# A change to a kernel

A Trainium2 kernel in raw Bass. Each change is traced through the code before it is run; then its result is given, and at the end why.

## The inputs

From the reference program:

~~~python
D_MODEL = 1024
BATCH = 1
SEQ = 256
DEPTH = 2
N_A_LAYERS = DEPTH // 2
N_B_LAYERS = DEPTH - N_A_LAYERS
PLE_DIM = 256
DN_ALPHA = (2.0 * DEPTH) ** 0.25
DN_BETA = (8.0 * DEPTH) ** -0.25
NORM_EPS = 1e-5
ML_HEADS = 8
ML_QK_DIM = D_MODEL // (2 * ML_HEADS)
ML_V_DIM = D_MODEL // ML_HEADS
ML_CHUNK = 64
ML_Q_END = ML_HEADS * ML_QK_DIM
ML_K_END = 2 * ML_HEADS * ML_QK_DIM
ML_V_END = ML_K_END + ML_HEADS * ML_V_DIM
ML_I_END = ML_V_END + ML_HEADS
ML_F_END = ML_I_END + ML_HEADS
ML_IN_COLS = ML_F_END + D_MODEL
MLA_HEADS = 8
MLA_NOPE_DIM = 128
MLA_ROPE_DIM = 64
MLA_V_DIM = 128
MLA_KV_RANK = 256
MLA_Q_RANK = 384
ROPE_THETA = 10000.0
ATTN_BLOCK = 128
PEER_HEADS = 8
PEER_N_KEYS = 128
PEER_N_EXPERTS = PEER_N_KEYS * PEER_N_KEYS
PEER_KEY_DIM = 256
PEER_HALF = PEER_KEY_DIM // 2
PEER_TOPK = 16
PEER_BLOCK = 128
DEPTH_2 = 1
RET_HEADS = 4
RET_QK_DIM = 128
RET_V_DIM = 256
RET_CHUNK = 128
RET_QK_W = RET_HEADS * RET_QK_DIM
RET_V_W = RET_HEADS * RET_V_DIM
def setup_inputs(seed=0):
    out = dict(first_inputs(seed))
    for name, value in second_inputs(seed + 1).items():
        if name != "x":
            out[name + "_2"] = value
    return out
def setup_inputs(seed=0):
    import zlib
    import numpy as np
    out = dict(_drawn_inputs(seed))
    spreads = {}
    factors = {'kv_norm_g': 4.924, 'b_q_norm_g': 6.532, 'na_rel_bias_2': 8.0, 'ffn2_post_norm_2': 3.654}
    for name, (base, spread) in spreads.items():
        noise = np.random.default_rng([zlib.crc32(name.encode()), seed]).standard_normal(out[name].shape)
        drawn = base * np.exp(spread * noise) if base else spread * noise
        out[name] = __import__('jax').numpy.asarray(drawn.astype(out[name].dtype))
    for name, factor in factors.items():
        out[name] = (out[name] * factor).astype(out[name].dtype)
    return out
~~~

## The kernel

This version passes the check below. Parts that the changes do not touch are left out, as marked.

~~~python
from contextlib import ExitStack
import numpy as np
import concourse.bass as bass
from concourse import mybir
P = 128
D = 1024
T = 256
TB = T // P
KC = D // P
RING = 4
BODY = 8
F32 = mybir.dt.float32
# ... lines 13 to 20 left out
LAYERS = 2
# ... lines 22 to 35 left out
LATENTS = KV_RANK + ROPE + Q_RANK
MLA_SCALE = (128 + 64) ** -0.5
TOPK = 16
EXPERT_TILES = 128
GROUP = 4
GROUPS = T // GROUP
LOOPED_U = 48
# ... lines 43 to 51 stand in the diff
PEER_TILES = [("wq", 16), ("keys", 2), ("u", EXPERT_TILES), ("v", EXPERT_TILES), ("ple_proj", 2), ("ple_gate", 8)]
STREAM = (
    [("a_qk", 8), ("a_v", 8), ("a_og", 8), ("a_out", 8)]
    + [(f"{n}0", k) for n, k in PEER_TILES]
    + [("kv_q_down", 8), ("uq_rope", 3), ("up_k", 2), ("up_v", 2), ("uq_nope", 3), ("b_out", 8)]
    + [(f"{n}1", k) for n, k in PEER_TILES]
    + [("ffn1_in", 2 * FF_TILES), ("ffn1_out", FF_TILES)]
# ... lines 59 to 66 left out
def starts(items):
    out, at = {}, 0
    for name, n in items:
        out[name] = at
        at += n
    return out
# ... lines 73 to 89 left out
def u_slot(layer, j):
    return SLOT[f"u{layer}"] + j + min(max(j - FIRST_GROUP, 0), GROUPS)
def group_slot(layer, n):
    return u_slot(layer, FIRST_GROUP + n) + 1
def tiles_with_gates(layer, j):
    return (EXPERT_TILES - FIRST_GROUP - 1) * layer + j - FIRST_GROUP
def gated_before(j):
    return GROUP * min(max(j - FIRST_GROUP, 0), GROUPS)
# ... lines 98 to 110 left out
TILE = starts(STREAM)
SPLIT_STAGES = {"a_qk", "a_v", "a_og", "a_out", "b_out", "wq0", "u0", "v0", "ple_gate0", "kv_q_down", "wq1", "u1", "v1", "ple_gate1", "ffn1_in", "ffn1_out",
                "rqk", "rv", "rg", "nqk", "nv", "g_ret", "g_na", "ret_out", "mix_out", "ffn2_in", "ffn2_out"}
# ... lines 114 to 120 stand in the diff
    for name, n in STREAM:
        for j in range(n if name in SPLIT_STAGES else 0):
            k = int(low_on_pool(name, j))
            done[k] += 1
            out.append((k, done[k]))
# ... lines 126 to 131 stand in the diff
def program(nc, a, out):
    with ExitStack() as ctx:
        def sbuf(name, shape, dt=F32):
            return ctx.enter_context(nc.sbuf_tensor(name, shape, dt))
        def sem(name):
            return ctx.enter_context(nc.semaphore(name))
# ... lines 138 to 140 left out
        big = sbuf("big", [P, EXPERT_TILES * T])
# ... lines 142 to 149 stand in the diff
        iota = sbuf("iota", [P, P])
        zeros = sbuf("zeros", [P, 512], BF16)
# ... lines 152 to 156 left out
        def shaped(v, *shape):
            if len(shape) == 1:
                return v
            names = "abcd"[:len(shape)]
            return v.rearrange(f"p ({' '.join(names)}) -> p {' '.join(names)}",
                               **{k: s for k, s in zip(names, shape)})
        def buf(at, *shape):
            return shaped(big[:, at:at + int(np.prod(shape))], *shape)
        BK = 2048
        acc = ps[:, 0:4, :]
        def acc_rows(tb):
            return ps[:, 2 * tb:2 * tb + 2, :].rearrange("p a b -> p (a b)")
        def bank(s):
            return ps[:, 4 + s % 4, :]
# ... lines 171 to 177 left out
        def gelu_of(j):
# ... lines 179 to 184 stand in the diff
        firsts = shaped(ps[:, 2, :], TB, 2 * H8, TOPK)
# ... lines 186 to 190 left out
        def expert_rows(j, turns):
            at = turns * (BODY * T) + j * T
# ... lines 193 to 198 stand in the diff
        xt_split = sem("xt_split")
# ... lines 200 to 203 left out
        tiles_begun = sem("tiles_begun")
        slot_full = [sem(f"slot_full{i}") for i in range(4)]
        slot_moved = [sem(f"slot_moved{i}") for i in range(4)]
# ... lines 207 to 250 left out
        gelu_ready = sem("gelu_ready")
        gates_kept = sem("gates_kept")
        tiles_gated = sem("tiles_gated")
        inner_step = sem("inner_step")
        decay_wanted = sem("decay_wanted")
        stored = sem("stored")
        def tile_here(pe, i, turns=0):
# ... lines 258 to 260 left out
        def tall(i):
            return ring[:, i % RING, :].rearrange("p (k n) -> p k n", k=KC)
# ... lines 263 to 270 stand in the diff
            i = TILE[name] + j
            tile_here(act, i, turns * (BODY // RING))
            part_free(act, i, turns)
            nc.scalar.copy(part(w_hi, i)[:, used(name)], tile(i)[:, used(name)]).then_inc(tiles_hi, 1)
        def low_here(eng, n, turns=0):
            on, count = LOW[n]
            eng.wait_ge(tiles_low[on], turns * BODY + count)
        def take_low(eng, name, j, turns=0):
            i, n = TILE[name] + j, SPLIT[name] + j
            eng.wait_ge(tiles_hi, turns * BODY + n + 1)
            at = used(name)
            eng.tensor_tensor(part(w_lo, i)[:, at], tile(i)[:, at], part(w_hi, i)[:, at], ALU.subtract
                              ).then_inc(tiles_low[LOW[n][0]], 1)
        def slot_free(pe, s, turns=0):
            if s >= 4:
                pe.wait_ge(slot_moved[s % 4], turns + s // 4)
        def slot_here(eng, s, turns=0):
            eng.wait_ge(slot_full[s % 4], turns + s // 4 + 1)
        def moved(eng, s, n=1):
            for k in range(max(s, s + n - 4), s + n):
                eng.wait_ge(slot_moved[k % 4], k // 4 + 1)
        def full(ins, s):
            return ins.then_inc(slot_full[s % 4], 1)
        def free(ins, s):
            return ins.then_inc(slot_moved[s % 4], 1)
        def acc_here(eng, name, tb=TB - 1):
            eng.wait_ge(acc_full, TB * ACC[name] + tb + 1)
        def acc_gone(eng, name):
            eng.wait_ge(acc_moved, TB * ACC[name] + TB)
# ... lines 300 to 312 left out
        AFTER_PEER = ["kv_q_down", "ffn1_in"]
# ... lines 314 to 329 left out
        peer_q = big[:, 112 * T:128 * T].rearrange("p (j t) -> p j t", t=T)
# ... lines 331 to 350 left out
        act_hi = nc.alloc_sbuf_tensor_at("act_hi", [P, FF_TILES, T], F32R, offset=big_at)
# ... lines 352 to 357 stand in the diff
        rqk = buf(0, TB, 2 * RET_H, 2, 64)
# ... lines 359 to 362 left out
        na_qk = buf(7 * BK, KC, T)
# ... lines 364 to 381 left out
        merged = buf(0, TB, D)
# ... lines 383 to 389 left out
        def _(sp):
            def load(name, w, j):
                i = TILE[name] + j
                if i >= RING:
# ... lines 394 to 396 left out
                    else:
                        sp.wait_ge(tiles_begun, i - RING + 2)
                sp.dma_start(tile(i)[:, 0:w.shape[2]], w[j]).then_inc(tile_landed[i % RING], 16)
            def stream(name, w):
                n, j = w.shape[0], 0
# ... lines 402 to 408 stand in the diff
                            low_here(sp, SPLIT[name] + BODY + j - RING, turns - 1)
# ... lines 410 to 421 left out
        def _(pool):
# ... lines 423 to 425 left out
            def load_rows(k, wait=None):
                if k:
                    pool.wait_ge(rows_used, k)
                if wait:
                    pool.wait_ge(*wait)
                for r in range(ROW_SETS[k]):
                    pool.dma_start(rows[:, r, :], a[f"rows{k}"][r:r + 1, :].to_broadcast([P, D])).then_inc(rows_in, 16)
            def load_p(layer):
                moved(pool, group_slot(layer, GROUPS - 1))
                pool.dma_start(pT, a[f"p{layer}"]).then_inc(p_in, 16)
            def experts(layer):
# ... lines 437 to 442 left out
                for j in range(LOOPED_U, EXPERT_TILES):
# ... lines 444 to 448 left out
                    if 0 <= n < GROUPS:
                        if n >= 2:
                            pool.wait_ge(place_rows, GROUPS * layer + n - 1)
                        of = slots[:, GROUP * n:GROUP * n + GROUP]
                        nc.gpsimd.tensor_tensor(distance[:, n % 2], iota[:, None, :].to_broadcast([P, GROUP, P]),
# ... lines 454 to 467 stand in the diff
# ... lines 468 to 470 left out
            for dst, name in ((ret_cos, "ret_cos"), (ret_sin, "ret_sin"), (na_colmask, "na_colmask"),
# ... lines 472 to 478 stand in the diff
            def begins_tile(mm):
                mm.then_inc(tiles_begun, 1)
# ... lines 481 to 495 left out
            def hi_here(name, j, turns=0):
# ... lines 497 to 502 stand in the diff
                slot_free(pe, s, turns * 2)
                hi, lo = (part(t, i).rearrange("p (k n) -> p k n", k=KC) for t in (w_hi, w_lo))
                for k in range(KC):
                    mm = nc.tensor.matmul(bank(s)[:, 0:T], hi[:, k, :], x_hi[:, k, :], start=(k == 0), stop=False)
                    if k == 0:
                        begins_tile(mm)
                    nc.tensor.matmul(bank(s)[:, 0:T], hi[:, k, :], x_lo[:, k, :], start=False, stop=False)
                lo_here(name, j, turns)
                for k in range(KC):
                    mm = nc.tensor.matmul(bank(s)[:, 0:T], lo[:, k, :], x_hi[:, k, :],
                                          start=False, stop=(k == KC - 1))
                full(mm, s)
            def split_wide(name, j, xs, k, first, last, turns=0, width=D, per_tile=1):
# ... lines 516 to 518 left out
                for tbs in ((0,), (1,)) if first or last else ((0, 1),):
                    if first:
                        acc_free(pe, name, tbs[0])
                    for n, (x, w) in enumerate(((xs[0], w_hi), (xs[1], w_hi), (xs[0], w_lo))):
                        if w is w_lo:
                            lo_here(name, j, turns)
                        for c in range(per_tile):
                            for tb in tbs:
                                for f, cnt in halves:
# ... lines 528 to 533 left out
                                    if n == c == tb == f == 0:
# ... lines 535 to 549 stand in the diff
# ... lines 550 to 552 left out
                    for c in range(2):
                        for tb in range(TB):
                            at = (2 * q + c) * P
# ... lines 556 to 565 stand in the diff
# ... lines 566 to 606 left out
            for h in range(H8):
# ... lines 608 to 616 left out
# ... lines 617 to 629 stand in the diff
# ... lines 630 to 654 left out
                def gate_group(n):
                    s = group_slot(layer, n)
                    slot_free(pe, s)
                    pe.wait_ge(gate_rows, GROUPS * layer + n + 1)
                    pe.wait_ge(place_rows, GROUPS * layer + n + 1)
                    for t in range(GROUP):
                        mm = nc.tensor.matmul(bank(s)[:, t * P:(t + 1) * P], place[:, n % 2, t],
# ... lines 662 to 668 stand in the diff
                    nc.tensor.matmul(acc[:, b, :], zeros[:, 0:P], zeros[:], start=True, stop=False)
                with pe.Fori(0, EXPERT_TILES // BODY, 1) as turns:
                    for j in range(BODY):
                        pe.wait_ge(staged, turns * BODY + (EXPERT_TILES * layer + j + 1))
# ... lines 673 to 677 left out
# ... lines 678 to 689 stand in the diff
# ... lines 690 to 750 left out
            for h in range(H8):
# ... lines 752 to 767 left out
                full(nc.tensor.matmul(bank(s)[:, P:T], mla_v[:, 1, h * P:(h + 1) * P], mla_pT[:, h % 2, T:T + P],
# ... lines 769 to 794 stand in the diff
# ... lines 795 to 837 left out
            for h in range(RET_H):
# ... lines 839 to 845 left out
                for tb in range(TB):
                    for m in range(TB):
                        at = m * T + tb * P
                        mm = nc.tensor.matmul(bank(s)[:, tb * T:(tb + 1) * T], ret_p[:, h % 2, at:at + P],
# ... lines 850 to 865 stand in the diff
# ... lines 866 to 897 left out
            def highs(name, first, last, following=None):
                for j in range(first, last):
                    take_high(act, name, j)
                if following:
                    take_high(act, following, 0)
            def split_from_slots(name, dst, n, first=1, following=None):
                for j in range(first, n + 2):
                    if j < n:
                        take_high(act, name, j)
                    elif j == n and following:
                        take_high(act, following, 0)
                    if j >= 2:
# ... lines 910 to 915 stand in the diff
# ... lines 916 to 959 left out
            for h in range(H8):
# ... lines 961 to 966 stand in the diff
            from_acc("a_og", lambda tb: ml_sig[:, tb, :], ACT.Sigmoid)
# ... lines 968 to 981 stand in the diff
                        for g in range(2):
                            s = SLOT[f"scores{layer}"] + 4 * half + 2 * tb + g
                            slot_here(act, s)
# ... lines 985 to 1002 stand in the diff
# ... lines 1003 to 1022 left out
# ... lines 1023 to 1029 stand in the diff
                    if 0 <= n - 2 < GROUPS:
                        keep_gates(n - 2)
                    if 0 <= n + 1 < GROUPS:
# ... lines 1033 to 1039 stand in the diff
                act.wait_ge(tiles_gated, tiles_with_gates(layer, EXPERT_TILES - 2))
# ... lines 1041 to 1046 left out
                act.wait_ge(tiles_gated, tiles_with_gates(layer, EXPERT_TILES - 1))
                for j in range(EXPERT_TILES - BODY + 1, EXPERT_TILES):
# ... lines 1049 to 1056 stand in the diff
                from_acc(f"ple_gate{layer}", lambda tb: ple_sig[:, tb, :], ACT.Sigmoid)
            peer(0)
            act.wait_ge(turn_ready, 2 * TURN["x1"] + 2)
# ... lines 1060 to 1120 left out
            for h in range(H8):
# ... lines 1122 to 1125 left out
                    exponents("mla", 0, h + 1, mla_p, ((0, P), (P, P + T)), MLA_SCALE)
# ... lines 1127 to 1132 stand in the diff
                for tb in range(TB):
# ... lines 1134 to 1137 left out
                act.sem_inc(sums_ready, 1)
# ... lines 1139 to 1156 stand in the diff
            def post_norm(name):
# ... lines 1158 to 1174 left out
            highs("rv", 1, 8, following="rg")
# ... lines 1176 to 1182 stand in the diff
            def na_out(h):
# ... lines 1184 to 1202 left out
            for h in range(RET_H):
# ... lines 1204 to 1217 left out
                act.sem_inc(slot_moved[s % 4], 1)
            act.sem_inc(sums_ready, 1)
# ... lines 1220 to 1228 stand in the diff
            rms_of(lambda tb: (x_rows, TB + tb + 1), lambda tb: X[:, tb, :])
# ... lines 1230 to 1234 left out
        def _(dve):
# ... lines 1236 to 1290 left out
            def lows(name, first, last, following=None):
                for j in range(first, last):
# ... lines 1293 to 1298 stand in the diff
            def acc_moved_up_to(name, tb):
# ... lines 1300 to 1422 left out
            def gated_heads(tb, features):
                for h in range(features.start // P, features.stop // P):
                    k = H8 * tb + h
# ... lines 1426 to 1432 stand in the diff
# ... lines 1433 to 1486 left out
            def gates_from_exps(layer):
# ... lines 1488 to 1494 left out
# ... lines 1495 to 1503 stand in the diff
                dve.wait_ge(routes_here, layer + 1)
                V.tensor_copy(slots, routes[:, 0, T:2 * T]).then_inc(routes_turned, 1)
                def rows_of(n):
                    if n >= 2:
                        slot_here(dve, group_slot(layer, n - 2))
                    tokens = slice(GROUP * n, GROUP * n + GROUP)
                    over = lambda v: v[:, :, None].to_broadcast([P, GROUP, P])
                    tt(gated_rows[:, n % 2], iota[:, None, :].to_broadcast([P, GROUP, P]),
                       over(routes[:, 0, tokens]), ALU.is_equal)
                    wait()
                    V.tensor_tensor(gated_rows[:, n % 2], gated_rows[:, n % 2], over(routes[:, 1, tokens]), ALU.mult
                                    ).then_inc(gate_rows, 1)
                def apply_gates(n):
                    s = group_slot(layer, n)
                    dve.wait_ge(gates_kept, GROUPS * layer + n + 1)
                    tiles = slice(0, FIRST_GROUP + n + 1)
# ... lines 1520 to 1525 stand in the diff
                    h = expert_rows(j, 0)[:, 0:done]
                    V.tensor_tensor(h, gelu_of(j)[:, 0:done], h, ALU.mult).then_inc(tiles_gated, 1)
                for j in range(FIRST_GROUP, EXPERT_TILES):
                    n = j - FIRST_GROUP
                    if not low_on_pool(f"u{layer}", j):
# ... lines 1531 to 1543 stand in the diff
                                    ALU.subtract).then_inc(staged, 1)
# ... lines 1545 to 1550 left out
                for j in range(EXPERT_TILES - BODY + 1, EXPERT_TILES):
                    take_low(dve, f"v{layer}", j)
# ... lines 1553 to 1561 stand in the diff
# ... lines 1562 to 1668 left out
# ... lines 1669 to 1697 stand in the diff
            post_norm("ffn1_out", 0.5)
# ... lines 1699 to 1719 left out
# ... lines 1720 to 1726 stand in the diff
# ... lines 1727 to 1754 left out
            for h in range(RET_H):
# ... lines 1756 to 1765 left out
                dve.sem_inc(slot_moved[s % 4], 1)
# ... lines 1767 to 1773 stand in the diff
# ... lines 1774 to 1780 left out
            for name, dst, gate in (("ret_out", merged_tmp, sig_ret), ("na_out", merged, sig_na)):
                for tb in range(TB):
                    acc_here(dve, name, tb)
# ... lines 1784 to 1792 stand in the diff
# ... lines 1793 to 1812 left out
    first = np.clip(c - 8, 0, 48)[:, None]
# ... lines 1814 to 1831 left out
    for g, at in enumerate(GATE_ROWS):
        gate_w[:, at] = w[:, 2048 + g * H8:2048 + (g + 1) * H8]
    kv_up, uq = i["kv_w_up"].reshape(KV_RANK, H8, 2 * P), i["b_w_uq"][0].reshape(Q_RANK, H8, P + ROPE)
    at = np.clip(np.arange(64)[None, :] - np.arange(64)[:, None] + 15, 0, 30)
# ... lines 1836 to 1888 left out
~~~

## The check

Each version is built for the chip and then run in the instruction-level simulator with its race detector on. The run must end, and the outputs must be finite and agree with the reference within bounds. A version can fail by a data race, a semaphore race, a deadlock, NaN or inf, wrong values, a read of memory that it has not written, or a refusal by the build. The simulator fills memory that was never written with NaN and refuses most reads of bytes that still belong to an earlier tile. The race detector takes semaphore waits and drains, with what follows from them, as order. Queue order serves between TensorE's matmuls and transposes, except in the row-tile case below; on another engine it does not order a compute instruction's write after an earlier compute instruction's read, whatever the distance. It also counts as data races, when nothing orders them, two engines on one PSUM bank and 32-partition quadrant, reads included; two matmuls from different row tiles of one tiling mode into one bank and quadrant; and two Pool instructions in which different Q7 cores both read or both write the same 16 partitions, the cores being counted from each operand's start partition. A wait on an engine's compute instruction covers its earlier compute instructions. Most reads of SBUF or PSUM bytes last written under another tensor's name are refused, padding included.

## Change 1, to the kernel above

~~~diff
--- before.py
+++ after.py
@@ -43,9 +43,7 @@
 FIRST_GROUP = 52
 EXPS_AT = 40
 RET_H = 4
-FILLERS = {"ml_out": (24, "a_og"), "ln0_0": (28, "a_out"), "x1": (12, "ple_gate0"), "ln1_0": (28, "b_out"),
-           "rms1": (40, "ple_gate1"), "rms2": (40, "ffn1_out"), "merged": (8, "na_out"), "rms3": (40, "mix_out")}
-FILLERS_AFTER = 8
+FILLERS = {"ml_out": 24, "ln0_0": 28, "x1": 12, "ln1_0": 28, "rms1": 40, "rms2": 40, "merged": 8, "rms3": 40}
 RET_SCALE = 128 ** -0.5
 NA_SCALE = 64 ** -0.5
 FF_TILES = 2816 // P
@@ -114,7 +112,11 @@
 PART_TURNS = ["ml_out", "ln0_0", "ln0_1", "x1", "ln1_0", "ln1_1", "rms1", "rms2", "ret", "merged", "rms3"]
 SPLIT = starts([(name, n if name in SPLIT_STAGES else 0) for name, n in STREAM])
 TILE_NAMES = [name for name, n in STREAM for _ in range(n)]
+TURNED_STAGES = ("a_out", "wq0", "ple_gate0", "kv_q_down", "wq1", "ple_gate1", "ffn1_in", "rqk", "ret_out", "mix_out",
+                 "ffn2_in")
 def low_on_pool(name, j):
+    if name in TURNED_STAGES:
+        return j == 0
     return name in ("u0", "u1") and (j < FIRST_GROUP or (j < FIRST_GROUP + GROUPS and j % 2 == 1))
 def low_counts():
     out, done = [], [0, 0]
@@ -126,6 +128,8 @@
     return out
 LOW = low_counts()
 SLOT = starts(SLOT_ORDER)
+SECOND = starts([(name, n - (FIRST_GROUP if name in ("u0", "u1") else 0)) for name, n in STREAM
+                 if name in ("wq0", "u0", "wq1", "u1", "ffn1_in", "nqk", "ffn2_in")])
 ACC = {name: n for n, name in enumerate(ACC_ORDER)}
 TURN = {name: n for n, name in enumerate(TURN_ORDER)}
 ROW_SETS = [2, 2, 2, 2, 1, 1, 1]
@@ -142,8 +146,8 @@
         X = sbuf("X", [P, TB, D])
         w_hi = sbuf("w_hi", [P, 2, D], F32R)
         w_lo = sbuf("w_lo", [P, 2, D], F32R)
-        x_hi = sbuf("x_hi", [P, KC, T], F32R)
-        x_lo = sbuf("x_lo", [P, KC, T], F32R)
+        x_parts = sbuf("x_parts", [P, 2, KC, T], F32R)
+        x_hi, x_lo = x_parts[:, 0], x_parts[:, 1]
         SC = sbuf("SC", [P, 4096])
         tops = sbuf("tops", [P, 1024])
         ident = sbuf("ident", [P, P])
@@ -179,6 +183,7 @@
             return ps[:, 2 + j % 2, 0:T] if gated_before(j) < T else gelus[:, j % 2]
         pT = shaped(SC[:, 0:512], 2, T)
         expert_tokens = big[:, :].rearrange("p (e t) -> p t e", t=T)
+        seconds = shaped(tops[:, 0:1024], 4, T)
         TV = shaped(tops[:, 0:512], TB, 2 * H8, TOPK)
         TI = shaped(tops[:, 512:1024].bitcast(U32), TB, 2 * H8, TOPK)
         TIf = shaped(ps[:, 1, :], TB, 2 * H8, TOPK)
@@ -193,6 +198,9 @@
             return big[:, at:at + T] if isinstance(turns, int) else big[:, ds(at, T)]
         tiles_hi = sem("tiles_hi")
         tiles_low = [sem("tiles_low_dve"), sem("tiles_low_pool")]
+        seconds_here = sem("seconds_here")
+        gates_activated = sem("gates_activated")
+        gelus_done = sem("gelus_done")
         staged_hi = sem("staged_hi")
         staged = sem("staged")
         x_hi_ready = sem("x_hi_ready")
@@ -263,8 +271,11 @@
         def part(t, i):
             return t[:, i % 2, :]
         def part_free(eng, i, turns=0):
-            if not isinstance(turns, int) or (i >= 2 and TILE_NAMES[i - 2] in SPLIT_STAGES):
-                eng.wait_ge(tiles_begun, turns * BODY + i)
+            before = i - 2
+            while isinstance(turns, int) and before >= 0 and TILE_NAMES[before] not in SPLIT_STAGES:
+                before -= 2
+            if before >= 0:
+                eng.wait_ge(tiles_begun, turns * BODY + before + 2)
         def used(name):
             return slice(0, LATENTS if name == "kv_q_down" else D)
         def take_high(act, name, j, turns=0):
@@ -352,6 +363,8 @@
         act_lo = nc.alloc_sbuf_tensor_at("act_lo", [P, FF_TILES, T], F32R, offset=big_at + 9 * BK * 4)
         act_f = buf(3 * BK + 1024, T)
         silu_g = buf(3 * BK, 4, T)
+        gate_sum = buf(3 * BK + 1280, T)
+        up_sum = buf(3 * BK + 1536, T)
         xn = buf(4 * BK, TB, D)
         na_bias = buf(5 * BK, TB, H8, 4, 64)
         post_tmp = buf(7 * BK, TB, D)
@@ -402,7 +415,7 @@
                 if n >= 3 * BODY:
                     for j in range(BODY):
                         load(name, w, j)
-                    looped = LOOPED_U if low_on_pool(name, 0) else n - n % BODY
+                    looped = LOOPED_U if name in ("u0", "u1") else n - n % BODY
                     with sp.Fori(1, looped // BODY, 1) as turns:
                         for j in range(BODY):
                             i = TILE[name] + j
@@ -454,14 +467,15 @@
                                                 of[:, :, None].to_broadcast([P, GROUP, P]), ALU.subtract
                                                 ).then_inc(distances, 1)
             load_rows(0, (gates_split, 1))
-            experts(0)
-            load_rows(1, (tiles_gated, tiles_with_gates(0, EXPERT_TILES - 1)))
-            load_p(0)
-            load_rows(2)
-            experts(1)
-            load_rows(3, (tiles_gated, tiles_with_gates(1, EXPERT_TILES - 1)))
-            load_p(1)
-            load_rows(4)
+            take_low(pool, "a_out", 0)
+            for layer in range(LAYERS):
+                take_low(pool, f"wq{layer}", 0)
+                experts(layer)
+                load_rows(2 * layer + 1, (tiles_gated, tiles_with_gates(layer, EXPERT_TILES - 1)))
+                load_p(layer)
+                take_low(pool, f"ple_gate{layer}", 0)
+                load_rows(2 * layer + 2)
+                take_low(pool, AFTER_PEER[layer], 0)
             pool.wait_ge(turn_ready, 2 * TURN["rms1"] + 2)
             for tb in range(TB):
                 for r in range(2):
@@ -472,7 +486,11 @@
                               (ret_logit, "ret_logit"), (ret_up, "ret_up"), (ret_down, "ret_down")):
                 src = a[name] if name != "ret_logit" else a[name].to_broadcast([P, 2 * RET_H])
                 pool.dma_start(dst, src).then_inc(mix_in, 16)
+            take_low(pool, "rqk", 0)
             load_rows(5)
+            take_low(pool, "ret_out", 0)
+            take_low(pool, "mix_out", 0)
+            take_low(pool, "ffn2_in", 0)
             load_rows(6)
         @block.tensor
         def _(pe):
@@ -497,6 +515,43 @@
                 pe.wait_ge(tiles_hi, turns * BODY + (SPLIT[name] + j + 1))
             def lo_here(name, j, turns=0):
                 low_here(pe, SPLIT[name] + j, turns)
+            def x_hi_of(turn, q):
+                pe.wait_ge(x_hi_ready, 4 * PART_TURNS.index(turn) + q + 2)
+            def first_tall(name, s, turn):
+                i = TILE[name]
+                hi_here(name, 0)
+                slot_free(pe, s)
+                hi, lo = (part(t, i).rearrange("p (k n) -> p k n", k=KC) for t in (w_hi, w_lo))
+                for k in range(KC):
+                    if k % 2 == 0:
+                        x_hi_of(turn, k // 2)
+                    mm = nc.tensor.matmul(bank(s)[:, 0:T], hi[:, k, :], x_hi[:, k, :], start=(k == 0), stop=False)
+                    if k == 0:
+                        begins_tile(mm)
+                for k in range(KC):
+                    if k % 2 == 0:
+                        moved(pe, SLOT[f"turn_{turn}"] + k // 2)
+                    nc.tensor.matmul(bank(s)[:, T:2 * T], hi[:, k, :], x_lo[:, k, :], start=False, stop=False)
+                lo_here(name, 0)
+                for k in range(KC):
+                    mm = nc.tensor.matmul(bank(s)[:, 0:T], lo[:, k, :], x_hi[:, k, :],
+                                          start=False, stop=(k == KC - 1))
+                full(mm, s)
+            def split_twin(name, j, s, turns=0):
+                i = TILE[name] + j
+                hi_here(name, j, turns)
+                slot_free(pe, s, turns * 2)
+                hi, lo = (part(t, i).rearrange("p (k n) -> p k n", k=KC) for t in (w_hi, w_lo))
+                both = bank(s).rearrange("p (a t) -> p a t", a=2)
+                for k in range(KC):
+                    mm = nc.tensor.matmul(both, hi[:, k, :], x_parts[:, :, k, :], start=(k == 0), stop=False)
+                    if k == 0:
+                        begins_tile(mm)
+                lo_here(name, j, turns)
+                for k in range(KC):
+                    mm = nc.tensor.matmul(bank(s)[:, 0:T], lo[:, k, :], x_hi[:, k, :],
+                                          start=False, stop=(k == KC - 1))
+                full(mm, s)
             def split_tall(name, j, s, turns=0):
                 i = TILE[name] + j
                 hi_here(name, j, turns)
@@ -535,15 +590,17 @@
                                         begins_tile(mm)
                     if last:
                         mm.then_inc(acc_full, 1)
-            def split_to_acc(name, width=D, per_tile=1):
+            def split_to_acc(name, width=D, per_tile=1, turn=None):
                 for k in range(0, KC, per_tile):
+                    if turn and k % 2 == 0:
+                        moved(pe, SLOT[f"turn_{turn}"] + k // 2)
                     split_wide(name, k // per_tile, (x_hi, x_lo), k, k == 0, k == KC - per_tile,
                                width=width, per_tile=per_tile)
             def turn_over(name, src, width=P):
                 if name in FILLERS:
                     s = SLOT[f"turn_{name}"]
                     slot_free(pe, s)
-                    for _ in range(FILLERS[name][0]):
+                    for _ in range(FILLERS[name]):
                         nc.tensor.matmul(bank(s), zeros[:, 0:P], zeros[:], start=True, stop=True)
                 for q in range(4):
                     if q % 2 == 0:
@@ -556,10 +613,6 @@
                             mm = nc.tensor.transpose(bank(s)[:, (2 * c + tb) * P:(2 * c + tb + 1) * P],
                                                      src[:, tb, at:at + P], ident[:])
                     full(mm, s)
-                if name in FILLERS:
-                    acc_gone(pe, FILLERS[name][1])
-                    for _ in range(FILLERS_AFTER):
-                        nc.tensor.matmul(acc[:, 0, :], zeros[:, 0:P], zeros[:], start=True, stop=True)
             def tokens(src):
                 return lambda k, tb: src[:, k, tb * P:(tb + 1) * P]
             pe.wait_ge(xt_in, 16)
@@ -617,13 +670,12 @@
                 full(nc.tensor.matmul(bank(s)[:, T:T + 129], w[:, T:T + P], ml_v[:, 1, h, :],
                                       start=False, stop=True), s)
             turn_over("ml_out", ml_hn)
-            moved(pe, SLOT["turn_ml_out"], 4)
-            split_to_acc("a_out")
+            split_to_acc("a_out", turn="ml_out")
             def peer(layer):
                 turn_over(f"ln{layer}_0", X)
-                moved(pe, SLOT[f"turn_ln{layer}_0"], 4)
-                for j in range(16):
-                    split_tall(f"wq{layer}", j, SLOT[f"wq{layer}"] + j)
+                first_tall(f"wq{layer}", SLOT[f"wq{layer}"], f"ln{layer}_0")
+                for j in range(1, 16):
+                    split_twin(f"wq{layer}", j, SLOT[f"wq{layer}"] + j)
                 moved(pe, SLOT[f"wq{layer}"], 16)
                 for half in range(2):
                     i = TILE[f"keys{layer}"] + half
@@ -662,7 +714,7 @@
                                               gated_rows[:, n % 2, t], start=True, stop=True)
                     full(mm, s)
                 for j in range(LOOPED_U + 2, EXPERT_TILES):
-                    split_tall(f"u{layer}", j, u_slot(layer, j))
+                    (split_twin if j >= FIRST_GROUP else split_tall)(f"u{layer}", j, u_slot(layer, j))
                     if 0 <= j - FIRST_GROUP < GROUPS:
                         gate_group(j - FIRST_GROUP)
                 for b in range(4):
@@ -678,12 +730,10 @@
                 pe.wait_ge(p_in, 16 * (layer + 1))
                 to_acc(f"ple_proj{layer}", tokens(pT), 2)
                 turn_over(f"ln{layer}_1", X)
-                moved(pe, SLOT[f"turn_ln{layer}_1"], 4)
-                split_to_acc(f"ple_gate{layer}")
+                split_to_acc(f"ple_gate{layer}", turn=f"ln{layer}_1")
             peer(0)
             turn_over("x1", X)
-            moved(pe, SLOT["turn_x1"], 4)
-            split_to_acc("kv_q_down", width=LATENTS)
+            split_to_acc("kv_q_down", width=LATENTS, turn="x1")
             pe.wait_ge(latents_ready, 1)
             for q, parts in enumerate((((0, 0), (P, 1)), ((320, 0), (320 + P, 1)), ((320 + 2 * P, 0), (None, 1)))):
                 s = SLOT["latents"] + q
@@ -769,26 +819,27 @@
                                       start=False, stop=True), s)
             b_out_of(H8 - 1)
             peer(1)
-            def ffn(n):
+            def ffn(n, turn):
                 sbase = SLOT[f"ffn{n}"]
-                with pe.Fori(0, 2 * FF_TILES // BODY, 1) as turns:
-                    for j in range(BODY):
-                        split_tall(f"ffn{n}_in", j, sbase + j, turns)
+                first_tall(f"ffn{n}_in", sbase, turn)
+                for j in range(1, BODY):
+                    split_twin(f"ffn{n}_in", j, sbase + j)
+                with pe.Fori(1, 2 * FF_TILES // BODY, 1) as turns:
+                    for j in range(BODY, 2 * BODY):
+                        split_twin(f"ffn{n}_in", j, sbase + j, turns - 1)
                 for j in range(2 * FF_TILES - 2 * FF_TILES % BODY, 2 * FF_TILES):
-                    split_tall(f"ffn{n}_in", j, sbase + j)
+                    split_twin(f"ffn{n}_in", j, sbase + j)
                 for j in range(FF_TILES):
-                    moved(pe, sbase + 2 * j + 1)
+                    pe.wait_ge(inner_step, 3 * (FF_TILES * (n - 1) + j + 1))
                     split_wide(f"ffn{n}_out", j, (act_hi, act_lo), j, j == 0, j == FF_TILES - 1)
             turn_over("rms1", xn)
-            moved(pe, SLOT["turn_rms1"], 4)
-            ffn(1)
+            ffn(1, "rms1")
             turn_over("rms2", xn)
-            moved(pe, SLOT["turn_rms2"], 4)
-            split_to_acc("rqk")
+            split_to_acc("rqk", turn="rms2")
             split_to_acc("rv")
             split_to_acc("rg")
             for j in range(8):
-                split_tall("nqk", j, SLOT["nqk"] + j)
+                split_twin("nqk", j, SLOT["nqk"] + j)
             turn_over("rqk", rqk_rot.rearrange("p t h a b -> p t (h a b)"))
             split_to_acc("nv", width=512, per_tile=2)
             def na_scores(h):
@@ -850,16 +901,13 @@
                                               ret_v[:, m, h * T:(h + 1) * T], start=(m == 0), stop=(m == 1))
                 full(mm, s)
             turn_over("ret", ret_y.rearrange("p t h n -> p t (h n)"))
-            moved(pe, SLOT["turn_ret"], 4)
-            split_to_acc("ret_out")
+            split_to_acc("ret_out", turn="ret")
             moved(pe, SLOT[("na", "out", H8 - 1)])
             to_acc("na_out", tokens(na_oT), 4)
             turn_over("merged", merged)
-            moved(pe, SLOT["turn_merged"], 4)
-            split_to_acc("mix_out")
+            split_to_acc("mix_out", turn="merged")
             turn_over("rms3", xn)
-            moved(pe, SLOT["turn_rms3"], 4)
-            ffn(2)
+            ffn(2, "rms3")
         @block.scalar
         def _(act):
             step = Steps(act, act_step)
@@ -910,6 +958,17 @@
                         s = SLOT[name] + j - 2
                         slot_here(act, s)
                         free(S.copy(dst[:, j - 2, :], bank(s)[:, 0:T]), s)
+            def take_second(name, n, s, turns=0):
+                slot_here(act, s, turns * 2)
+                S.copy(seconds[:, (SECOND[name] + n) % 4, :], bank(s)[:, T:2 * T]).then_inc(seconds_here, 1)
+            def highs_and_seconds(name, n, following=None):
+                for j in range(1, n + 2):
+                    if j < n:
+                        take_high(act, name, j)
+                    elif j == n and following:
+                        take_high(act, following, 0)
+                    if j >= 2:
+                        take_second(name, j - 2, SLOT[name] + j - 2)
             def from_slots(name, dst, n):
                 for j in range(n):
                     s = SLOT[name] + j
@@ -961,6 +1020,8 @@
                 if h + 1 < H8:
                     take_high(act, "a_og", h + 1)
                     ml_decay(h + 1)
+                else:
+                    take_high(act, "a_out", 0)
                 s = SLOT[("ml", "out", h)]
                 slot_here(act, s)
                 free(S.copy(ml_raw[:, :, h, :], bank(s).rearrange("p (t n) -> p t n", t=TB)[:, :, 0:129]), s)
@@ -968,14 +1029,12 @@
             act.wait_ge(consts_in, 16 * CONST_LOADS)
             sqrt_table()
             square_roots(16)
-            take_high(act, "a_out", 0)
             turned_parts("ml_out", GAIN_ML)
-            highs("a_out", 1, 8)
+            highs("a_out", 1, 8, following="wq0")
             square_roots(2)
             def peer(layer):
-                take_high(act, f"wq{layer}", 0)
                 turned_parts(f"ln{layer}_0")
-                split_from_slots(f"wq{layer}", peer_q, 16)
+                highs_and_seconds(f"wq{layer}", 16)
                 highs(f"u{layer}", 0, 2)
                 for half in range(2):
                     for tb in range(TB):
@@ -985,18 +1044,29 @@
                             at = tb * 2048 + (8 * half + 4 * g) * P
                             free(S.copy(SC[:, at:at + 512], bank(s)), s)
                 def experts(j, turns=0):
-                    s, done = u_slot(layer, j), gated_before(j)
+                    s = u_slot(layer, j)
                     slot_here(act, s, turns * 2)
+                    free(S.activation(expert_rows(j, turns), bank(s)[:, 0:T], ACT.Gelu), s)
+                def second_of(j):
+                    if j >= FIRST_GROUP + 4:
+                        act.wait_ge(gelus_done, gelus_before(j - 3))
+                    take_second(f"u{layer}", j - FIRST_GROUP, u_slot(layer, j))
+                def gelus_before(j):
+                    return (EXPERT_TILES - FIRST_GROUP) * layer + j - FIRST_GROUP
+                def experts_with_gates(j):
+                    done, total = gated_before(j), seconds[:, (SECOND[f"u{layer}"] + j - FIRST_GROUP) % 4]
+                    moved(act, u_slot(layer, j))
+                    if done < T:
+                        ins = S.activation(expert_rows(j, 0)[:, done:T], total[:, done:T], ACT.Gelu)
+                        if not done:
+                            ins.then_inc(gelus_done, 1)
                     if done:
                         k = tiles_with_gates(layer, j)
                         if k > 2:
                             act.wait_ge(tiles_gated, k - 2)
-                        S.activation(gelu_of(j)[:, 0:done], bank(s)[:, 0:done], ACT.Gelu).then_inc(gelu_ready, 1)
-                        if done == T:
-                            act.wait_ge(gelu_ready, k)
-                            act.sem_inc(slot_moved[s % 4], 1)
-                    if done < T:
-                        free(S.activation(expert_rows(j, turns)[:, done:T], bank(s)[:, done:T], ACT.Gelu), s)
+                        S.activation(gelu_of(j)[:, 0:done], total[:, 0:done], ACT.Gelu).then_inc(gelus_done, 1)
+                        act.wait_ge(gelus_done, gelus_before(j + 1))
+                        act.sem_inc(gelu_ready, 1)
                 def keep_gates(n):
                     s = group_slot(layer, n)
                     slot_here(act, s)
@@ -1023,7 +1093,12 @@
                 S.activation(FV[:], FV[:], ACT.Exp).then_inc(softmax_exps, 1)
                 for j in range(EXPS_AT, EXPERT_TILES):
                     take_high(act, f"u{layer}", j)
-                    experts(j - 2)
+                    if j - 2 < FIRST_GROUP:
+                        experts(j - 2)
+                    else:
+                        second_of(j - 2)
+                    if j - 3 >= FIRST_GROUP:
+                        experts_with_gates(j - 3)
                     n = j - FIRST_GROUP
                     if 0 <= n < GROUPS:
                         places(n)
@@ -1033,7 +1108,9 @@
                         distances_of(n + 1)
                 take_high(act, f"v{layer}", 0)
                 for j in range(EXPERT_TILES - 2, EXPERT_TILES):
-                    experts(j)
+                    second_of(j)
+                    experts_with_gates(j - 1)
+                experts_with_gates(EXPERT_TILES - 1)
                 def stage(j, turns=0):
                     act.wait_ge(tiles_begun, turns * BODY + (TILE[f"v{layer}"] + j - BODY + 2))
                     S.copy(x_hi[:, j % BODY, :], expert_rows(j, turns)).then_inc(staged_hi, 1)
@@ -1049,8 +1126,8 @@
                     take_high(act, f"v{layer}", j)
                     if j + 1 < EXPERT_TILES:
                         stage(j + 1)
+                take_high(act, f"ple_gate{layer}", 0)
                 square_roots(2)
-                take_high(act, f"ple_gate{layer}", 0)
                 from_acc(f"ple_proj{layer}", lambda tb: ple_side[:, tb, :], ACT.Copy)
                 turned_parts(f"ln{layer}_1")
                 highs(f"ple_gate{layer}", 1, 8, following=AFTER_PEER[layer])
@@ -1127,6 +1204,7 @@
                 s = SLOT[("mla", "out", h)]
                 slot_here(act, s)
                 S.copy(x_hi[:, h, :], bank(s)[:, 0:T]).then_inc(mla_out_hi, 1)
+            take_high(act, "wq1", 0)
             square_roots(2)
             peer(1)
             def rms_of(ready, src):
@@ -1139,18 +1217,21 @@
             def ffn(n):
                 base, looped = SLOT[f"ffn{n}"], 2 * FF_TILES // BODY
                 def gate(j, turns=0):
-                    s = base + 2 * j
-                    slot_here(act, s, turns * 2)
-                    before = s + 1 - 8
-                    act.wait_ge(slot_moved[before % 4], turns * 2 + (before // 4 + 1))
-                    free(S.activation(silu_g[:, j % 4, :], bank(s)[:, 0:T], ACT.Silu), s)
+                    act.wait_ge(slot_moved[(base + 2 * j) % 4], turns * 2 + ((base + 2 * j) // 4 + 1))
+                    if j >= 4 or n == 2 or not isinstance(turns, int):
+                        act.wait_ge(inner_step, turns * 12 + 3 * (FF_TILES * (n - 1) + j - 3))
+                    S.activation(silu_g[:, j % 4, :], gate_sum, ACT.Silu).then_inc(gates_activated, 1)
                 def pair(j, turns=0):
                     take_high(act, f"ffn{n}_in", 2 * j + 1, turns)
+                    take_second(f"ffn{n}_in", 2 * j, base + 2 * j, turns)
+                    take_high(act, f"ffn{n}_in", 2 * j + 2, turns)
                     gate(j, turns)
-                    take_high(act, f"ffn{n}_in", 2 * j + 2, turns)
-                with act.Fori(0, looped, 1) as turns:
-                    for j in range(4):
-                        pair(j, turns)
+                    take_second(f"ffn{n}_in", 2 * j + 1, base + 2 * j + 1, turns)
+                for j in range(4):
+                    pair(j)
+                with act.Fori(1, looped, 1) as turns:
+                    for j in range(4, 8):
+                        pair(j, turns - 1)
                 for j in range(4 * looped, FF_TILES):
                     pair(j)
                 highs(f"ffn{n}_out", 1, FF_TILES, following="rqk" if n == 1 else None)
@@ -1176,7 +1257,7 @@
             from_acc("rv", lambda tb: ret_v[:, tb, :], ACT.Copy)
             highs("rg", 1, 8, following="nqk")
             from_acc("rg", lambda tb: ret_g[:, tb, :], ACT.Silu)
-            split_from_slots("nqk", na_qk, 8, following="nv")
+            highs_and_seconds("nqk", 8, following="nv")
             turned("rqk", rqkT)
             highs("nv", 1, 4, following="g_ret")
             from_acc("nv", lambda tb: na_v[:, tb, :], ACT.Copy, width=512)
@@ -1220,9 +1301,8 @@
             square_roots(8)
             from_acc("g_na", lambda tb: sig_na[:, tb, :], ACT.Sigmoid)
             turned_parts("ret")
-            highs("ret_out", 1, 8)
+            highs("ret_out", 1, 8, following="mix_out")
             acc_here(act, "na_out")
-            take_high(act, "mix_out", 0)
             turned_parts("merged")
             highs("mix_out", 1, 8, following="ffn2_in")
             post_norm("mix_out")
@@ -1293,6 +1373,15 @@
                     take_low(dve, name, j)
                 if following:
                     take_low(dve, following, 0)
+            def add_second(name, n, s, dst, turns=0):
+                dve.wait_ge(seconds_here, turns * BODY + SECOND[name] + n + 1)
+                free(V.tensor_tensor(dst, bank(s)[:, 0:T], seconds[:, (SECOND[name] + n) % 4], ALU.add), s)
+            def lows_and_sums(name, first, n, dst):
+                for j in range(first, n + 2):
+                    if j < n:
+                        take_low(dve, name, j)
+                    if j >= 2:
+                        add_second(name, j - 2, SLOT[name] + j - 2, dst[:, j - 2, :])
             def rows_here():
                 counts["rows"] += 1
                 dve.wait_ge(rows_in, 16 * sum(ROW_SETS[:counts["rows"]]))
@@ -1426,7 +1515,6 @@
                     at = ml_hn[:, tb, h * P:(h + 1) * P]
                     stt(at, at, col[:, 5, k:k + 1], ml_sig[:, tb, h * P:(h + 1) * P], ALU.mult, ALU.mult)
             by_halves(gated_heads)
-            take_low(dve, "a_out", 0)
             turned_parts("ml_out", GAIN_ML)
             lows("a_out", 1, 8)
             dve.wait_ge(x_in, 16)
@@ -1495,9 +1583,8 @@
                 wait()
                 dve.sem_inc(routes_ready, 1)
             def peer(layer):
-                take_low(dve, f"wq{layer}", 0)
                 turned_parts(f"ln{layer}_0")
-                lows(f"wq{layer}", 1, 16)
+                lows_and_sums(f"wq{layer}", 1, 16, peer_q)
                 moved(dve, SLOT[f"scores{layer}"], 8)
                 routing(layer)
                 gates_from_exps(layer)
@@ -1520,6 +1607,9 @@
                     h = expert_tokens[:, GROUP * n:GROUP * n + GROUP, tiles].rearrange("p t e -> p e t")
                     free(V.tensor_tensor(h, h, bank(s).rearrange("p (t e) -> p e t", t=GROUP)[:, tiles, :], ALU.mult),
                          s)
+                def sum_of(j):
+                    add_second(f"u{layer}", j - FIRST_GROUP, u_slot(layer, j),
+                               seconds[:, (SECOND[f"u{layer}"] + j - FIRST_GROUP) % 4])
                 def gate_tile(j):
                     done, k = gated_before(j), tiles_with_gates(layer, j)
                     dve.wait_ge(gelu_ready, k)
@@ -1531,13 +1621,17 @@
                         take_low(dve, f"u{layer}", j)
                     if n < GROUPS:
                         rows_of(n)
+                    if n >= 2:
+                        sum_of(j - 2)
                     if 0 <= n - 2 < GROUPS:
                         apply_gates(n - 2)
-                    if gated_before(j - 2):
-                        gate_tile(j - 2)
+                    if gated_before(j - 3):
+                        gate_tile(j - 3)
                 take_low(dve, f"v{layer}", 0)
                 for j in range(EXPERT_TILES - 2, EXPERT_TILES):
-                    gate_tile(j)
+                    sum_of(j)
+                    gate_tile(j - 1)
+                gate_tile(EXPERT_TILES - 1)
                 def stage(j, turns=0):
                     dve.wait_ge(staged_hi, turns * BODY + (EXPERT_TILES * layer + j + 1))
                     V.tensor_tensor(x_lo[:, j % BODY, :], expert_rows(j, turns), x_hi[:, j % BODY, :],
@@ -1553,9 +1647,8 @@
                     if j + 1 < EXPERT_TILES:
                         stage(j + 1)
                 layer_norm(f"v{layer}")
-                take_low(dve, f"ple_gate{layer}", 0)
                 turned_parts(f"ln{layer}_1")
-                lows(f"ple_gate{layer}", 1, 8, following=AFTER_PEER[layer])
+                lows(f"ple_gate{layer}", 1, 8)
                 for tb in range(TB):
                     dve.wait_ge(acc_moved, TB * ACC[f"ple_gate{layer}"] + tb + 1)
                     tt(ple_sig[:, tb, :], ple_sig[:, tb, :], ple_side[:, tb, :], ALU.mult)
@@ -1669,29 +1762,32 @@
             def ffn(n):
                 base, looped = SLOT[f"ffn{n}"], 2 * FF_TILES // BODY
                 def product(j, turns=0):
-                    s = base + 2 * j + 1
-                    slot_here(dve, s, turns * 2)
-                    dve.wait_ge(slot_moved[(s - 1) % 4], turns * 2 + ((s - 1) // 4 + 1))
                     at = slice(j, j + 1) if isinstance(turns, int) else ds(turns * 4 + j, 1)
                     inner = act_f[:, None, :]
-                    k = turns * 8 + 2 * (FF_TILES * (n - 1) + j)
-                    V.tensor_tensor(inner, silu_g[:, j % 4:j % 4 + 1, :], bank(s)[:, None, 0:T], ALU.mult
+                    k = turns * 12 + 3 * (FF_TILES * (n - 1) + j)
+                    dve.wait_ge(gates_activated, turns * 4 + FF_TILES * (n - 1) + j + 1)
+                    dve.wait_ge(slot_moved[(base + 2 * j + 1) % 4], turns * 2 + ((base + 2 * j + 1) // 4 + 1))
+                    V.tensor_tensor(inner, silu_g[:, j % 4:j % 4 + 1, :], up_sum[:, None, :], ALU.mult
                                     ).then_inc(inner_step, 1)
                     dve.wait_ge(inner_step, k + 1)
                     V.tensor_copy(act_hi[:, at, :], inner).then_inc(inner_step, 1)
                     dve.wait_ge(inner_step, k + 2)
-                    free(V.tensor_tensor(act_lo[:, at, :], inner, act_hi[:, at, :], ALU.subtract), s)
-                    dve.wait_ge(slot_moved[s % 4], turns * 2 + (s // 4 + 1))
+                    V.tensor_tensor(act_lo[:, at, :], inner, act_hi[:, at, :], ALU.subtract).then_inc(inner_step, 1)
+                    dve.wait_ge(inner_step, k + 3)
                 def pair(j, turns=0):
                     take_low(dve, f"ffn{n}_in", 2 * j + 1, turns)
+                    add_second(f"ffn{n}_in", 2 * j, base + 2 * j, gate_sum, turns)
                     take_low(dve, f"ffn{n}_in", 2 * j + 2, turns)
+                    add_second(f"ffn{n}_in", 2 * j + 1, base + 2 * j + 1, up_sum, turns)
                     product(j, turns)
-                with dve.Fori(0, looped, 1) as turns:
-                    for j in range(4):
-                        pair(j, turns)
+                for j in range(4):
+                    pair(j)
+                with dve.Fori(1, looped, 1) as turns:
+                    for j in range(4, 8):
+                        pair(j, turns - 1)
                 for j in range(4 * looped, FF_TILES):
                     pair(j)
-                lows(f"ffn{n}_out", 1, FF_TILES, following="rqk" if n == 1 else None)
+                lows(f"ffn{n}_out", 1, FF_TILES)
             pre_norm()
             turned_parts("rms1", GAIN_FFN1)
             ffn(1)
@@ -1720,7 +1816,7 @@
             wait()
             dve.sem_inc(turn_ready, 2)
             lows("rg", 0, 8)
-            lows("nqk", 0, 8)
+            lows_and_sums("nqk", 0, 8, na_qk)
             take_low(dve, "nv", 0)
             turned("rqk", rqkT)
             lows("nv", 1, 4, following="g_ret")
@@ -1767,7 +1863,7 @@
                 if h + 1 < RET_H:
                     lows("g_na", 2 * h + 1, 2 * h + 3)
                 else:
-                    lows("g_na", 2 * h + 1, 2 * h + 2, following="ret_out")
+                    lows("g_na", 2 * h + 1, 2 * h + 2)
             mean_square_roots(2 * RET_H, T, RMS_EPS, src=3)
             acc_gone(dve, "rg")
             def gated_retention(tb, features):
@@ -1784,9 +1880,8 @@
                     V.tensor_tensor(dst[:, tb, :], gate[:, tb, :], acc_rows(tb), ALU.mult).then_inc(acc_moved, 1)
             acc_moved_up_to("na_out", TB - 1)
             by_halves(lambda tb, at: tt(merged[:, tb, at], merged[:, tb, at], merged_tmp[:, tb, at], ALU.add))
-            take_low(dve, "mix_out", 0)
             turned_parts("merged")
-            lows("mix_out", 1, 8, following="ffn2_in")
+            lows("mix_out", 1, 8)
             post_norm("mix_out", 1.0)
             pre_norm()
             turned_parts("rms3", GAIN_FFN2)
~~~

### Trace

1. The diff, hunk by hunk.
   - `FILLERS` becomes plain counts and the fillers after a turn go.
   - `TURNED_STAGES` sends tile 0 of eleven stages to Pool for its low part.
   - `SECOND` counts the second halves.
   - `x_hi` and `x_lo` become views of `x_parts`.
   - `seconds` lies on `tops[:, 0:1024]`, four slots of 256.
   - Three semaphores are new: `seconds_here`, `gates_activated`, `gelus_done`.
   - `part_free` steps back past tiles that are not split.
   - `gate_sum` and `up_sum` are new views of `big`.
   - SP's `looped` test now names `u0` and `u1`.
   - Pool gains `take_low` calls.
   - TensorE gains `first_tall` and `split_twin`, and a wait per quarter in `split_to_acc`.
   - ACT and DVE split each evacuation: ACT copies columns T:2T to `seconds`, DVE adds columns 0:T and frees the slot.
   - The gated expert tiles use this path, with GELU one trip later.
   - The FFN peels its first turn.

2. Pool's low order. `LOW` counts in STREAM order: a_out, wq0, u0, ple_gate0, kv_q_down, wq1, u1, ple_gate1, ffn1_in, rqk, ret_out, mix_out, ffn2_in. Pool's program issues a_out, then per layer wq, experts, ple_gate and AFTER_PEER (kv_q_down, ffn1_in), then rqk, ret_out, mix_out, ffn2_in. The lists match, and DVE drops each of the `TURNED_STAGES` tiles: its `following` or its own `take_low` call is removed.

3. Does the peeled FFN still count right? Tiles 1 to 8 are split by the plain pairs j=0..3, and trip turns=1 handles 2j+1, 2j+2 for j=4..7, which is 9 to 16, with `turns - 1` = 0. All are on DVE, adding eight a trip. SP's first looped trip waits on tiles 4 to 11, also on DVE. The count holds.

4. Is the PSUM accumulation in `first_tall` sound? The k=0 matmul with `start=True` clears the written-bits of the whole bank. The first x_lo matmul into T:2T therefore overwrites and later ones add, as the Trainium skill's PSUM page states for a group opened with `first_mm`. `split_twin` writes 2 x 256 = 512 fp32, one bank. The low product then adds to columns 0:T only, and the sum of both halves restores all three products.

5. `part_free`: for an ordinary tile `before + 2` equals i, the old value. For a skipped one it waits that the tile after the last user of that half has begun. TensorE order makes the last user finished by then. Closed.

6. Can ACT overwrite a `seconds` slot that is still needed? For wq, slot n needs slot n-4 read. `take_second` waits `slot_here(s)`, filled only after `slot_free` saw s-4 moved, and that increment is DVE's add. For gated tiles ACT's GELU also reads the slot. `second_of(56)` waits `gelus_before(53)` = 1, which is tile 52 finished. At j=127 it waits 72, covering tiles 52 to 123. The reuse is ordered.

7. The tails of the expert loops. ACT's loop ends at j=127 with `second_of(125)` and `experts_with_gates(124)`; the tail does 126 with 125, 127 with 126, then 127. DVE does `sum_of(125)` and `gate_tile(124)`, then the same tail. Each of the 76 tiles gives one `gelus_done`, and 75 give a `gelu_ready`. Nothing is skipped.

8. Does delaying GELU by one trip keep its order against `apply_gates`? On ACT at trip j, the old code ran `experts(j - 2)` and then `keep_gates(n - 2)` with n = j-52. The new code runs `second_of(j - 2)`, then `experts_with_gates(j - 3)`, and the printed `keep_gates(n - 2)` is unchanged.
   At j=54, n=2: ACT copies the second half of tile 52 into `seconds`; j-3 = 51 is below FIRST_GROUP, so no gated GELU runs; then `keep_gates(0)` runs. The rows of tile 52 are first written by `experts_with_gates(52)` at j=55.
   On DVE at j=54: `sum_of(52)`, then `apply_gates(0)`. That waits `dve.wait_ge(gates_kept, GROUPS * layer + n + 1)` = 1 in layer 0. It takes `tiles = slice(0, FIRST_GROUP + n + 1)` = 0..52 and multiplies `expert_tokens` for tokens 0:4 in place, tile 52 included.
   So DVE reads and writes tokens 0:4 of tile 52 in `big`, while ACT's `expert_rows(52, 0)[:, 0:256]` covers the same bytes one trip later.

9. Could another wait order the two? `experts_with_gates(52)` waits `moved(act, u_slot(layer, 52))`, which is DVE's sum, issued before `apply_gates(0)`. Tile 52 has done = 0, so there is no `tiles_gated` wait. Before it, ACT at j=55 runs `take_high` and `second_of(53)`. Let x = u_slot(52). The group slot is x+1 and u_slot(53) is x+2, whose fill needs only x-2 moved, not x+1. The free of x+1 by `apply_gates(0)` is therefore not awaited. From DVE's side, `gates_kept` covers ACT's instructions through `keep_gates(0)`, before that GELU. No order exists either way.

10. A middle trip: j=84, n=32. `apply_gates(30)` covers tiles 0..82, while `experts_with_gates(82)` comes at j=85 and writes columns 120:256, with group 30 at 120:124. Its `tiles_gated` wait, k-2 with k=30, reaches tile 80, gated by DVE at its j=83, before this `apply_gates`. The last group, n=63 at j=117, has tile 115 and done = 252, so ACT writes 252:256 at j=118 under the same overlap. All 64 groups are exposed. If ACT writes last, those four tokens also lose their gate, since `gate_tile` covers only 0:done.

11. FFN: `gate` waits for DVE's gate sum, and `product` waits `gates_activated` and the up sum. `gate_sum` is rewritten for j+1 only after DVE waits `gates_activated` for j in `product(j)`. That part is ordered.

12. Forecast: `apply_gates(n)` on DVE and the delayed GELU of tile 52+n on ACT touch the same bytes of `big` with no order, on every schedule, from layer 0's first group. Reading stale or unwritten bytes and wrong values would be consequences of that overlap; whether those bytes were written earlier rests on omitted lines. A data race is expected first.

Verdict before the run: it fails with a data race (chance of passing: 4 in 100).

### Result

The version failed with a data race.

~~~text
RaceCondition: Single-core race (core 0)
WRITE(big) without proper synchronization with prior op WRITE(big) which is DVE instruction #458, but this WRITE is only synchronized with DVE instructions through #457.
Prior Instruction I-18298 : DVE TensorTensor wait:S[gates_kept]>=1 out=[dt.float32@big_set:[[32768, 128], [256, 53], [1, 4]]] in=[dt.float32@big_set:[[32768, 128], [256, 53], [1, 4]], dt.float32@ps_set+3584:[[4096, 128], [1, 53], [128, 4]]] op=AluOpType.mult  update:S[slot_moved3]++1
Current Instruction I-13018 : ACT Activation wait:S[slot_moved2]>=30 out=[dt.float32@big_set+13312:[[32768, 128], [1, 256]]] in=[dt.float32@tops_set:[[1024, 128], [1, 256]], 0, 1, 0] func=ActivationFunctionType.Gelu  update:S[gelus_done]++1
~~~

## Trying a fix

Steps 8 and 9 found it: DVE #458, waiting `gates_kept`>=1, is `apply_gates(0)` over 53 tiles; the ACT Gelu at `big`+13312 is tile 52, one trip later. The keep and apply of group n must both follow `experts_with_gates` of tile 52+n, so both move one trip.

~~~diff
--- before.py
+++ after.py
@@ -1103,6 +1103,6 @@
                     if 0 <= n < GROUPS:
                         places(n)
-                    if 0 <= n - 2 < GROUPS:
-                        keep_gates(n - 2)
+                    if 0 <= n - 3 < GROUPS:
+                        keep_gates(n - 3)
                     if 0 <= n + 1 < GROUPS:
                         distances_of(n + 1)
@@ -1624,6 +1624,6 @@
                     if n >= 2:
                         sum_of(j - 2)
-                    if 0 <= n - 2 < GROUPS:
-                        apply_gates(n - 2)
+                    if 0 <= n - 3 < GROUPS:
+                        apply_gates(n - 3)
                     if gated_before(j - 3):
                         gate_tile(j - 3)
~~~

At trip j ACT runs the GELU of tile j-3 before `keep_gates(n - 3)`, so DVE's `gates_kept` wait covers it. Tile j-3 needs kept groups only through n-4, one trip earlier. Group 63 falls at trip 118, inside the loop. TensorE's group n waits for group n-2, applied at trip n+1, before ACT needs tile 53+n begun. The risks are a left-out wait in `places` or a later fault. Chance of passing: 82 in 100.

The patched version passed the check.

The passing run confirms that the later `keep_gates` and `apply_gates` close the race in both layers, and that the slot counts and left-out waits allow it; the patched version was not run on a chip. It cures the fault and keeps the delayed GELU, but each group's PSUM slot is freed one trip later. "must both follow" is too strong for the keep: `apply_gates` could instead wait for `gelus_done`, a form that was not run.

## Why change 1 failed

The deciding rule is in the check's statement: a wait on an engine's compute instruction covers its earlier compute instructions, not later ones. Before the change `experts(j - 2)` ran ahead of `keep_gates(n - 2)`, so the wait for `gates_kept` covered the GELU too.

A chip is exposed as well: the Trainium skill's architecture page calls unsynchronised access by two engines to the same memory a real hazard.

The trace in hindsight. The forecast was right, by the real cause. Step 8 decided it, by placing the signal ahead of the GELU on ACT; step 9 showed that the GELU's own visible wait on DVE reaches only the sum, which is issued before `apply_gates(0)`.

The counts of steps 7 and 10 hold on recount: 76 and 75 signals, tiles 0..82 with columns 120:256 in the middle trip, 252:256 at the end. So does the 72 of step 6.

Step 9 rested partly on left-out lines (`places`, `distances_of`, most of `keep_gates`); the message settles that none of them orders the first pair. Step 2 rested on left-out lines of STREAM, and the patched version's pass bears its order out. Whether the multiply would read stale or unwritten bytes, left open in step 12, the failing run settles for the first pair: DVE #458 came before the GELU of tile 52 and its read was not refused, so it read stale bytes, not unwritten ones. The failing run did not reach the later groups of step 10; in the patched version they ran without a race.

To carry over. When a change moves a producer later in its engine's order, check whether it now comes after the signal on its own engine that a consumer's wait relied on to cover it, and whether the producer's own waits reach that consumer.
